# Two-layer trunk mixing attention, gated linear attention and gMLP with modulation

A Trainium2 kernel in Tile, and a series of changes to it. Each change is traced through the code, then its result is given.

The kernel keeps features on the partitions and tokens on the columns, and projects activations chunk by chunk into PSUM. Weights are loaded on the sync queue into two `wraw` slots and split into `hi` and `lo` parts; `mm_k` sums three products of weight and activation parts. Generator tasks for heads, GLA, gMLP and the modulation vectors are advanced between matmuls by a modelled clock `self.now`, which fixes the order of the instructions in the code. Scratch space comes from an arena whose slices are handed out by `take`, singly or through a `Ring`, so a slice is reused by code order. The framework tracks every read and write of a tile in that order and places the semaphores between the engines.

## The inputs

The reference program's inputs, by name, type and shape:

~~~text
x_prompt: float32 [1, 128, 2048]
x_sample: float32 [1, 512, 2048]
cache_attn_k: float32 [1, 1, 128, 2, 128]
cache_attn_v: float32 [1, 1, 128, 2, 128]
state_gla: float32 [1, 1, 2, 4, 128, 256]
cache_na_k: float32 [1, 1, 128, 8, 128]
cache_na_v: float32 [1, 1, 128, 8, 128]
c: float32 [1, 2048]
c_ctx: float32 [2048]
ada_w: float32 [2, 2048, 6144]
ada_b: float32 [2, 6144]
norm_g: float32 [2, 2048]
w_in_even: float32 [1, 2048, 5664]
w_in_odd: float32 [1, 2048, 7168]
w_out: float32 [2, 2048, 2048]
attn_sink: float32 [1, 8]
gla_wg: float32 [1, 2, 16, 512]
gla_bg: float32 [1, 2, 512]
gla_norm_g: float32 [1, 256]
na_bias: float32 [1, 8, 15, 31]
gmlp_norm_g: float32 [1, 1024]
gmlp_ws: float32 [1, 4, 128, 128]
gmlp_b: float32 [1, 4, 128]
final_norm_g: float32 [2048]
~~~

## The kernel

This version passes the check below. Parts that the changes do not touch are left out, as marked.

~~~python
from contextlib import ExitStack
import numpy as np
import concourse.bass as bass
import concourse.tile as tile
from concourse import mybir
from concourse.masks import make_identity
F32 = mybir.dt.float32
F32R = mybir.dt.float32r
BF16 = mybir.dt.bfloat16
U32 = mybir.dt.uint32
AF = mybir.ActivationFunctionType
ALU = mybir.AluOpType
AX = mybir.AxisListType
PSUM = bass.MemoryType.PSUM
D = 2048
KT = D // 128
NCTX = 128
NLAT = 512
T = NCTX + NLAT
HT = T // 2
NEG = -1e30
SC = 128 ** -0.5
ACTSET = "natural_log_exp_and_others"
WAIT = -1
class Trunk:
    def __init__(self, tc, d, es):
        self.tc, self.nc, self.d, self.es = tc, tc.nc, d, es
        self.n = 0
        self.now = 0.0
        self.tasks = []
        self.low = None
# ... lines 32 to 35 left out
        self.per = es.enter_context(tc.tile_pool(name="per", bufs=1))
        self.sml = es.enter_context(tc.tile_pool(name="sml", bufs=6))
        self.wp = es.enter_context(tc.tile_pool(name="wp", bufs=3))
        self.ps = es.enter_context(tc.tile_pool(name="ps", bufs=4, space=PSUM))
        self.ah = self.P([128, KT, 2 + T], "acth", F32R)
        self.al = self.P([128, KT, 2 + T], "actl", F32R)
        self.Y = self.P([128, KT, T], "Y")
        self.rstd = self.P([128, T], "rstd")
        self.adas = self.P([128, 512 + 4 * 256 + 256], "adas")
        def const(name, shape, dt=F32, src=None):
            t = self.P(shape, "c_" + name, dt)
            nc.scalar.dma_start(t, d[name] if src is None else src)
            return t
        self.cT = const("cT", [128, KT, 2])
        self.sel = const("sel", [128, 2])
        self.adab = const("ada_bT", [128, 2, 48])
        self.ng = const("norm_gT", [128, 2, KT])
        self.fg = const("final_gT", [128, KT])
        self.bg_g = const("gla_bgT", [128, 2, 4])
        self.gn = const("gla_gT", [128, 2])
# ... lines 56 to 61 left out
        self.ones = self.P([128, 128], "ones")
        nc.gpsimd.memset(self.ones, 1.0)
        self.b1 = self.P([128, 2, 16], "b1")
        nc.gpsimd.tensor_scalar(self.b1, self.adab[:, :, 16:32], 1.0, None, ALU.add)
# ... lines 66 to 68 left out
    def P(self, shape, name, dt=F32):
        return self.per.tile(shape, dt, tag=name, name=name)
    def t(self, pool, shape, tag, dt=F32, bufs=None):
        self.n += 1
        kw = {} if bufs is None else {"bufs": bufs}
        return pool.tile(shape, dt, tag=tag, name=f"{tag}{self.n}", **kw)
    def s(self, tag, w=1):
        return self.t(self.sml, [128, w], tag)
    def pj(self):
        return self.t(self.ps, [128, 512], "pj")
    def sm(self):
        return self.t(self.ps, [128, 512], "sm")
    def arena(self, slots):
        pool = self.tc.tile_pool(name=f"ar{self.n}", bufs=1)
        self.n += 1
        self.ar_pool = pool
        p = pool.__enter__()
        self.ar = self.t(p, [128, int(slots * T)], "arena")
        self.ar_at = 0
    def close_arena(self):
        self.ar_pool.__exit__(None, None, None)
    def take(self, w=T, n=None):
        def one():
            a = self.ar_at
            self.ar_at += w
            assert self.ar_at <= self.ar.shape[1], (self.ar_at, self.ar.shape)
            return self.ar[:, a : a + w]
        return one() if n is None else Ring([one() for _ in range(n)])
    def mm(self, out, lhsT, rhs, start=True, stop=True):
        n = 1
        for x in out.shape[1:]:
            n *= x
        r = lhsT.dtype == F32R
        cyc = n if r and n >= 256 else max(4 * n, 512)
        self.now += cyc / 2400.0
        self.nc.tensor.matmul(out, lhsT, rhs, start=start, stop=stop)
    def tr(self, out, in_):
        self.now += 0.213
        k = in_.shape[0]
        self.nc.tensor.transpose(out, in_, self.ident[:k, :k])
    def spawn(self, gen, delay=0.0, first=False):
        item = [self.now + delay, gen]
        if first:
            self.tasks.insert(0, item)
        else:
            self.tasks.append(item)
    def advance(self, item):
        try:
            w = next(item[1])
        except StopIteration:
            self.tasks.remove(item)
            return True
        item[0] = self.now + (0.3 if w == WAIT else w or 0.0)
        return w != WAIT
# ... lines 123 to 134 left out
    def need(self, *flags):
        for f in flags:
            guard = 0
            while f not in self.flags:
                assert self.tasks or self.low, ("nothing left to reach", f)
                self.now += 0.4
                self.stall += 0.4
                self.tick(4)
                guard += 1
                assert guard < 5000, f
    def wait(self, *flags):
        while any(f not in self.flags for f in flags):
            yield WAIT
    def act(self, out, in_, f, **kw):
        nc = self.nc
        if f in (AF.Exp, AF.Ln):
            if self.actset != "e":
                nc.scalar.preload_act_table_set(ACTSET)
                self.actset = "e"
        elif f == AF.Silu:
            self.actset = "s"
        nc.scalar.activation(out, in_, f, **kw)
    def wstart(self, chunks):
        self.chunks = chunks
        self.wq = [(c, g) for g in range(2) for c in range(4)]
        self.wq += [(c, g) for c in range(4, len(chunks)) for g in range(2)]
        self.wraw, self.wsp = 0, 0
        self.raws, self.parts = {}, {}
        self.wpools = [[self.wp, None, 3, "w", range(len(chunks))]]
        self.wfree_at = self.wload_at = 0.0
        self.whold = {}
        self.wtime = {}
    def wload(self):
        i = self.wraw
        if i >= len(self.wq):
            return
        c, g = self.wq[i]
        w, M = self.chunks[c][0:2]
        raw = self.t(self.wp, [128, 8, 128], "wraw", bufs=2)
        if M != 128:
            raw = raw.rearrange("p a b -> p (a b)")[:, : 8 * M].rearrange("p (a b) -> p a b", b=M)
        self.nc.sync.dma_start(raw, w[:, 8 * g : 8 * g + 8, :])
        self.raws[i] = raw
        self.wtime[i] = self.now + 4.0
        self.wraw += 1
    def wpump(self, force=False):
        nc = self.nc
        i = self.wsp
        if self.wraw < i + 2 and self.now >= self.wload_at:
            self.wload()
        if i >= len(self.wq) or (not force and self.now < max(self.wfree_at, self.wtime.get(i, self.now + 1))):
            return False
        c, g = self.wq[i]
        pool = next((p for p in reversed(self.wpools) if p[2] > 0 and c in p[4]), None)
        if pool is None:
            return False
        while self.wraw <= i:
            self.wload()
        M = self.chunks[c][1]
        pool[2] -= 1
        raw = self.raws.pop(i)
        hl = []
        for nm in ("hi", "lo"):
            x = self.t(pool[0], [128, 8, 128], pool[3] + nm, F32R, pool[1])
            if M != 128:
                x = x.rearrange("p a b -> p (a b)")[:, : 8 * M].rearrange("p (a b) -> p a b", b=M)
            hl.append(x)
        nc.scalar.activation(hl[0], raw, AF.Copy)
        nc.gpsimd.tensor_tensor(hl[1], raw, hl[0].bitcast(F32), ALU.subtract)
        self.parts[(c, g)] = hl
        self.whold[(c, g)] = pool
        self.wsp += 1
        self.wfree_at = self.now + 2.4
        self.wload_at = self.now + (0.0 if force else 3.6)
        return True
    def wget(self, c, g):
        while (c, g) not in self.parts:
            assert self.wpump(force=True), ("no room for weights", c, g)
        return self.parts[(c, g)]
    def wdone(self, c, g):
        self.whold.pop((c, g))[2] += 1
        del self.parts[(c, g)]
        self.wfree_at = max(self.wfree_at, self.now + 0.8)
    def cols(self, half, shift):
        if half == 0:
            return slice(0 if shift else 2, 2 + HT)
        return slice(2 + HT, 2 + T)
    def mm_k(self, c, k, outs):
        w, M, shift = self.chunks[c][0:3]
        hi, lo = (x[:, k % 8, :] for x in self.wget(c, k // 8))
        first, last = k == 0, k == KT - 1
        for a, b, st, sp in ((hi, self.ah, first, False), (hi, self.al, False, False), (lo, self.ah, False, last)):
            for p, half in outs:
                cs = self.cols(half, shift)
                self.mm(p[:M, : cs.stop - cs.start], a, b[:, k, cs], start=st, stop=sp)
# ... lines 230 to 249 left out
    def pair(self, c, after=None):
        for half in range(2):
            for i in (c, c + 1):
                if half == 0 and self.chunks[i][3]:
                    self.chunks[i][3]()
                self.half_chunk(i, half, half == 1)
            if after:
                self.spawn(after(half), first=True)
    def lin(self, dst, scale=1.0, perm=False, then=None):
# ... lines 259 to 261 left out
        def evac(pa, pb):
            M = dst.shape[0]
# ... lines 264 to 305 left out
    def rsqrt(self, out, x, t):
        nc = self.nc
        self.act(out, x, AF.Ln)
        self.act(out, out, AF.Exp, scale=-0.5)
        nc.vector.tensor_tensor(t, out, out, ALU.mult)
        nc.vector.tensor_tensor(t, t, x, ALU.mult)
        nc.vector.tensor_scalar(t, t, -0.5, 1.5, ALU.mult, ALU.add)
        nc.vector.tensor_tensor(out, out, t, ALU.mult)
    def rstd_half(self, ssq, half, x, t):
        c = slice(half * HT, half * HT + HT)
        p = self.sm()
        self.mm(p[:, :HT], self.ones, ssq[:, c])
        self.nc.vector.tensor_scalar(x[:, :HT], p[:, :HT], 1.0 / D, 1e-6, ALU.mult, ALU.add)
        yield
        self.rsqrt(self.rstd[:, c], x[:, :HT], t[:, :HT])
        yield
    def ssq_add(self, ssq, x, k, sq, c=slice(0, T)):
        nc = self.nc
        if k == 0:
            nc.scalar.activation(ssq[:, c], x[:, c], AF.Square)
        else:
            nc.scalar.activation(sq[:, c], x[:, c], AF.Square)
            nc.gpsimd.tensor_tensor(ssq[:, c], ssq[:, c], sq[:, c], ALU.add)
    def act_mod(self, l, k, x, t0, t1):
        nc = self.nc
        A = self.A[l]
        for c, a, b in ((0, t0, min(t1, NCTX)), (1, max(t0, NCTX), t1)):
            if a >= b:
                continue
            h = self.ah[:, k, 2 + a : 2 + b]
            nc.scalar.activation(h, x[:, a:b], AF.Copy, scale=A[:, k, c : c + 1])
            nc.vector.scalar_tensor_tensor(
                self.al[:, k, 2 + a : 2 + b], x[:, a:b], A[:, k, c : c + 1], h.bitcast(F32), ALU.mult, ALU.subtract
            )
    def act_plain(self, k, half):
        nc = self.nc
        a, b = half * HT, half * HT + HT
        h = self.ah[:, k, 2 + a : 2 + b]
        nc.scalar.activation(h, self.Y[:, k, a:b], AF.Copy)
        nc.vector.tensor_tensor(self.al[:, k, 2 + a : 2 + b], self.Y[:, k, a:b], h.bitcast(F32), ALU.subtract)
    def ada_task(self, jobs, pace):
        nc = self.nc
        cq = self.adas[:, 0:512].rearrange("p (a b) -> p a b", b=256)
        raws = [self.adas[:, 512 + 256 * i : 768 + 256 * i] for i in range(4)]
        junk = [self.adas[:, 1536 + 128 * i : 1664 + 128 * i].bitcast(BF16) for i in range(2)]
        for name, w, tiles, finish in jobs:
            part = self.part[name]
            for q in range(8):
                cs = slice(256 * q, 256 * q + 256)
                nc.sync.dma_start(cq, self.d["crow_s"][:, cs].partition_broadcast(128))
                def load(f):
                    if f < tiles:
                        nc.sync.dma_start(raws[f % 4], w[f, :, cs])
                for f in range(4):
                    load(f)
                yield 4.0
                for f in range(tiles):
                    if f:
                        load(f + 3)
                    for c in range(2):
                        acc = part[:, f, c : c + 1]
                        nc.vector.tensor_tensor_reduce(
                            junk[c], raws[f % 4], cq[:, c, :], 1.0, 0.0 if q == 0 else acc, ALU.mult, ALU.add, acc
                        )
                    yield pace
            finish()
            self.flags.add("ada_" + name)
            yield
    def fin_gate(self, l, part):
        for c in range(2):
            self.nc.vector.tensor_tensor(self.G[l][:, :, c], part[:, :, c], self.adab[:, l, 32:48], ALU.add)
    def fin_scale(self, l, part):
        nc = self.nc
        for c in range(2):
            nc.vector.tensor_tensor(self.A[l][:, :, c], part[:, :, c], self.b1[:, l, :], ALU.add)
            nc.vector.tensor_tensor(self.A[l][:, :, c], self.A[l][:, :, c], self.ng[:, l, :], ALU.mult)
    def fin_shift(self, l, part):
        nc = self.nc
        for c in range(2):
            nc.vector.tensor_tensor(part[:, :, c], part[:, :, c], self.adab[:, l, 0:16], ALU.add)
        nc.scalar.activation(self.ah[:, :, 0:2], part, AF.Copy)
        nc.vector.tensor_tensor(self.al[:, :, 0:2], part, self.ah[:, :, 0:2].bitcast(F32), ALU.subtract)
    def start(self):
        nc, d, tc, Y = self.nc, self.d, self.tc, self.Y
        crow = self.P([32, 128], "crow")
        nc.sync.dma_start(crow, d["crow"].rearrange("a (b c) -> (a b) c", c=128))
        self.act(self.cT, self.cT, AF.Silu)
        self.act(crow, crow, AF.Silu)
        nc.scalar.dma_start(d["crow_s"].rearrange("a (b c) -> (a b) c", c=128), crow)
        with tc.tile_pool(name="su", bufs=1) as su:
            self.wpools.append([su, 4, 4, "su", range(4)])
            cond = self.t(su, [128, KT, 32], "cond")
            nc.gpsimd.memset(cond, 0.0)
            nc.vector.tensor_copy(cond[:, :, 0:2], self.cT)
            ssq = self.t(su, [128, T], "ssq")
            sq, rt = self.adas[:, 0:T], self.adas[:, T : T + HT]
            rows = [self.adas[:, 1024 + 256 * i : 1280 + 256 * i] for i in range(2)]
            ring = Y[:, 4:16, :].rearrange("p a b -> p (a b)")
            raws = [ring[:, 1024 * i : 1024 * i + 1024].rearrange("p (a b) -> p a b", b=256) for i in range(7)]
            xs = [Y[:, i, :] for i in range(4)]
            def load(j):
                if j < 4 * KT:
                    f, q = j // 4, j % 4
                    nc.sync.dma_start(raws[j % 7], d["ada0"][f, :, 4 * q : 4 * q + 4, :])
            def load_x(f):
                if f < KT:
                    nc.sync.dma_start(xs[f % 4], d["xT"][:, f, :])
            banks = [[self.pj(), self.pj()], [self.pj(), self.pj()], [self.sm(), self.sm()], [self.sm()]]
            pm = self.sm()
            def mod(f):
                for kt in range(KT):
                    j = kt % 4
                    nc.tensor.matmul(
                        pm[32 * j : 32 * j + 32, 0:256],
                        cond[:, kt, :],
                        raws[(4 * f + kt // 4) % 7][:, kt % 4, :],
                        start=(kt < 4),
                        stop=(kt >= 12),
                    )
                    if kt % 4 == 3:
                        load(4 * f + kt // 4 + 7)
                self.now += 3.2
                nc.scalar.activation(rows[f % 2], pm[:, 0:256], AF.Copy)
            def tile_(f):
                self.mm(pm[:, 0:2], rows[f % 2][:, 0:128], self.sel)
                self.mm(pm[:, 2:4], rows[f % 2][:, 128:256], self.sel)
                nc.vector.tensor_scalar(
                    self.A[0][:, f, :], pm[:, 2:4], self.b1[:, 0, f : f + 1], self.ng[:, 0, f : f + 1], ALU.add, ALU.mult
                )
                sh = self.s("sh", 2)
                nc.vector.tensor_scalar(sh, pm[:, 0:2], self.adab[:, 0, f : f + 1], None, ALU.add)
                nc.scalar.activation(self.ah[:, f, 0:2], sh, AF.Copy)
                nc.vector.tensor_tensor(self.al[:, f, 0:2], sh, self.ah[:, f, 0:2].bitcast(F32), ALU.subtract)
                self.act_mod(0, f, xs[f % 4], 0, T)
                self.ssq_add(ssq, xs[f % 4], f, sq)
            def lead_k(k, cs):
                for c in cs:
                    self.mm_k(c, k, [(p, i) for i, p in enumerate(banks[c])])
                    if k % 8 == 7 and c < 3:
                        self.wdone(c, k // 8)
            for j in range(4):
                load(j)
            load_x(0)
            self.wload()
            load(4)
            load(5)
            self.wload()
            load(6)
            load_x(1)
            load_x(2)
            for f in range(KT):
                mod(f)
                if f:
                    lead_k(f - 1, (0, 1))
                else:
                    self.wpump(force=True)
                    self.wpump(force=True)
                tile_(f)
                load_x(f + 3)
                if f:
                    lead_k(f - 1, (2, 3))
                if f == 0:
                    self.wpump(force=True)
                    self.wpump(force=True)
                if f in (3, 4, 5, 9):
                    self.wpump(force=True)
            lead_k(KT - 1, (0, 1, 2, 3))
            for half in range(2):
                for _ in self.rstd_half(ssq, half, sq, rt):
                    pass
            for c in range(3):
                self.chunks[c][4](*banks[c])
            self.chunks[3][4](banks[3][0], None)
            self.half_chunk(3, 1, True)
            self.wpools.pop()
        self.actset = "s"
    def rope(self, q, sw):
        nc = self.nc
        s = slice(NCTX, T)
        for i, j in ((0, 1), (1, 0), (2, 3), (3, 2)):
            nc.sync.dma_start(sw[32 * i : 32 * i + 32, :], q[32 * j : 32 * j + 32, s])
        nc.vector.tensor_tensor(q[:, s], q[:, s], self.cos, ALU.mult)
        yield 4.5
        nc.vector.tensor_tensor(sw, sw, self.sin, ALU.mult)
        yield 1.2
        nc.vector.tensor_tensor(q[:, s], q[:, s], sw, ALU.add)
        yield 0.8
    def tok_major(self, src, dst):
        nc = self.nc
        p = self.sm()
# ... lines 496 to 501 left out
    def soft1(self, p, ps, mask, w, sinkcol):
        nc = self.nc
        mx, nm, den = self.s("mx"), self.s("nm"), self.s("den")
        nc.vector.tensor_tensor_reduce(p[:, :w], ps[:, :w], mask, 1.0, NEG, ALU.add, ALU.max, mx)
        if sinkcol is not None:
            nc.vector.tensor_scalar(nm, mx, sinkcol, -1.0, ALU.max, ALU.mult)
        else:
            nc.vector.tensor_scalar(nm, mx, -1.0, None, ALU.mult)
        self.act(p[:, :w], p[:, :w], AF.Exp, bias=nm, accum_out=den)
        es = None
        if sinkcol is not None:
            es = self.s("es")
            self.act(es, nm, AF.Exp, bias=sinkcol)
        return p[:, :w], den, es
    def soft2(self, p, den, es):
        nc = self.nc
        if es is not None:
            nc.vector.tensor_tensor(den, den, es, ALU.add)
        nc.vector.reciprocal(den, den)
        nc.vector.tensor_scalar(p, p, den, None, ALU.mult)
    def blocks(self, n, s1, s3, lag=3, gap=0.8):
        st = {}
        for t in range(n + lag):
            if 0 <= t - lag < n:
                s3(t - lag)
            if 0 <= t - 1 < n:
                self.soft2(*st[t - 1])
            if t < n:
                st[t] = s1(t)
            yield gap
    def even_head(self, h, q, k, vtok, sw, flag):
        nc = self.nc
        kv = h // 4
        sk = self.sink[:, h : h + 1]
        Yh = self.Y[:, h, :]
        yield from self.rope(q, sw)
        yield from self.wait(f"k{kv}", f"v{kv}")
        pT, ps4 = self.pT, {}
        info = {}
        def s1(t):
            p = self.pring.next()
            ps = self.sm()
            if t == 0:
                self.mm(ps[:, 0:128], q[:, 0:NCTX], k[:, 0:NCTX])
                info[t] = p
                return self.soft1(p, ps, self.emask[:, 128:256], 128, sk)
            b = t - 1
            qs = q[:, NCTX + 128 * b : NCTX + 128 * b + 128]
            c, kb = 0, {}
            if b > 0:
                self.mm(ps[:, 0:128], qs, k[:, NCTX + 128 * (b - 1) : NCTX + 128 * b])
                kb[b - 1] = 0
                c = 128
            self.mm(ps[:, c : c + 128], qs, self.ckT[:, kv, :])
            cc = c
            c += 128
            n2 = min(b + 2, 4) - b
            self.mm(ps[:, c : c + 128 * n2], qs, k[:, NCTX + 128 * b : NCTX + 128 * (b + n2)])
            for i in range(n2):
                kb[b + i] = c + 128 * i
            w = c + 128 * n2
            info[t] = (p, kb, cc)
            return self.soft1(p, ps, self.emask[:, 128:512] if b == 0 else self.emask[:, 0:w], w, sk)
        def s3(t):
            pt = self.sm()
            if t == 0:
                p = info[0]
                self.tr(pt[:, 0:128], p[:, 0:128])
                nc.vector.tensor_copy(p[:, 128:256], pt[:, 0:128])
                return
            p, kb, cc = info[t]
            b = t - 1
            j0, nb = min(kb), len(kb)
            for i in range(nb):
                self.tr(pt[:, 128 * i : 128 * i + 128], p[:, kb[j0 + i] : kb[j0 + i] + 128])
            self.tr(pt[:, 128 * nb : 128 * nb + 128], p[:, cc : cc + 128])
            base = j0 * 384 + (b - j0 + 1) * 128
            o = pT[:, base : base + 256 * nb].rearrange("p (a b) -> p a b", b=256)[:, :, 0:128]
            nc.vector.tensor_copy(o, pt[:, 0 : 128 * nb].rearrange("p (a b) -> p a b", b=128))
            nc.scalar.activation(pT[:, 1536 + 128 * b : 1664 + 128 * b], pt[:, 128 * nb : 128 * nb + 128], AF.Copy)
            if t == 1:
                po = self.sm()
                self.mm(po[:, 0:128], vtok[:, 0, :], info[0][:, 128:256])
                nc.scalar.activation(Yh[:, 0:NCTX], po[:, 0:128], AF.Copy)
        yield from self.blocks(5, s1, s3, 3, 2.0)
        self.flags.add(flag)
        yield 1.0
        po = self.sm()
        self.mm(po, self.cv[:, kv, :], pT[:, 1536:2048], stop=False)
        for j in range(4):
            b0, b1 = max(j - 1, 0), min(j + 2, 4)
            o0 = j * 384 + (b0 - j + 1) * 128
            self.mm(
# ... lines 595 to 599 left out
    def gla_elem(self, h, q, k):
        nc = self.nc
        v5 = lambda a: a.rearrange("p (a b) -> p a b", b=128)
        L = self.L
        if h:
            yield from self.wait(f"gla_free{h - 1}")
        self.etot = {}
        nc.sync.dma_start(L["wg"][0:32, :], self.d["gla_wgp"][:, h])
        yield 2.5
        for dr in (1, 0):
# ... lines 610 to 621 left out
            yield 1.6
            nc.vector.tensor_tensor(g, g, e, ALU.subtract)
            s = 1 if dr == 0 else -1
            nc.vector.tensor_tensor_scan(b128[:, ::s], L["scanm"], g[:, ::s], 0.0, ALU.mult, ALU.add)
            mid = 63 if dr == 0 else 64
            end = 127 if dr == 0 else 0
            b5 = v5(b128)
            yield
            etot = self.etot[dr] = self.s(f"etot{dr}", 5)
            self.act(etot, b5[:, :, end], AF.Exp, scale=1.0 / 16)
            e = L["gt"].next()
            nc.vector.tensor_tensor(v5(e), b5[:, :, end : end + 1].to_broadcast([128, 5, 128]), b5, ALU.subtract)
            e3 = L["gt"].next()
            self.act(e3, b128, AF.Exp, scale=1.0 / 16)
            yield
            self.act(e, e, AF.Exp, scale=1.0 / 16)
            nc.vector.tensor_tensor(L["Qp"][dr], q, e3, ALU.mult)
            g = L["gt"].next()
            nc.vector.tensor_tensor(v5(g), b5, b5[:, :, mid : mid + 1].to_broadcast([128, 5, 128]), ALU.subtract)
            yield 0.8
            nc.vector.tensor_tensor(L["KS"][dr], k, e, ALU.mult)
            e4 = L["gt"].next()
            self.act(e4, g, AF.Exp, scale=1.0 / 16)
            yield 0.8
            self.act(g, g, AF.Exp, scale=-1.0 / 16)
            nc.vector.tensor_tensor(L["QI"][dr], q, e4, ALU.mult)
            yield 0.8
            nc.vector.tensor_tensor(L["KI"][dr], k, g, ALU.mult)
            yield
        self.flags.add(f"gla_elem{h}")
        yield
    def gla_pe(self, h, etot):
        nc, d, L, Y = self.nc, self.d, self.L, self.Y
        v, At, O, Sb = L["vtok"], L["At"], L["O"], L["Sb"]
        c = lambda sc: slice(128 * sc, 128 * sc + 128)
        yield from self.wait(f"gla_elem{h}", f"gla_v{h}")
        etot = dict(self.etot)
        KS, KI, QI, Qp = L["KS"], L["KI"], L["QI"], L["Qp"]
        nc.sync.dma_start(Sb[:, 3, :], d["state_gla"][1, h])
        S = L["Sf"].next()
        nc.sync.dma_start(S, d["state_gla"][0, h])
        pb = self.sm()
        pa = self.sm()
        for i in range(4):
            self.tr(pa[:, c(i)], KS[1][:, c(i)])
        self.tr(pb[:, 0:128], KS[1][:, c(4)])
        self.tr(pb[:, 128:256], KS[0][:, c(4)])
        nc.scalar.activation(KS[1][:, 0:512], pa, AF.Copy)
        nc.scalar.activation(KS[1][:, 512:640], pb[:, 0:128], AF.Copy)
        nc.scalar.activation(KS[0][:, 512:640], pb[:, 128:256], AF.Copy)
# ... lines 672 to 695 left out
        yield
        def states(dr, order):
            out = {}
            for i, sc in enumerate(order):
# ... lines 700 to 715 left out
        def next_state(S, sc):
            S2 = L["Sf"].next()
            nc.vector.scalar_tensor_tensor(S2, S, etot[0][:, sc : sc + 1], p[sc], ALU.mult, ALU.add)
            return S2
# ... lines 720 to 747 left out
        sq, sq2 = L["gt"].next(), L["gt"].next()
        nc.scalar.activation(sq, O[:, 0, :], AF.Square)
        nc.vector.tensor_tensor(sq2, O[:, 1, :], O[:, 1, :], ALU.mult)
        yield 0.8
        nc.vector.tensor_tensor(sq, sq, sq2, ALU.add)
        yield 1.6
        rs = L["gt"].next()
        for half in range(2):
            cs = slice(half * HT, half * HT + HT)
            ps = self.sm()
            self.mm(ps[:, :HT], self.ones, sq[:, cs])
            nc.vector.tensor_scalar(sq[:, cs], ps[:, :HT], 1.0 / 256, 1e-6, ALU.mult, ALU.add)
        yield
        self.rsqrt(rs, sq, sq2)
        yield 0.8
        for b in range(2):
            y = Y[:, 8 + 2 * h + b, :]
            o = y if h == 3 and b == 1 else O[:, b, :]
            nc.vector.scalar_tensor_tensor(o, O[:, b, :], self.gn[:, b : b + 1], rs, ALU.mult, ALU.mult)
            if o is not y:
                yield from self.wait(f"gp{8 + 2 * h + b}")
                nc.vector.tensor_tensor(y, y, o, ALU.mult)
            yield
        self.flags.add(f"gla_done{h}")
        yield
    def out_evac(self, l, f, xsrc, spill):
        nc = self.nc
        box = {}
        def evac(pa, pb):
            G = self.G[l]
            y = self.Y[:, f, :]
            if pa is not None:
                x = box["x"]
                nc.vector.scalar_tensor_tensor(
# ... lines 782 to 785 left out
                )
                self.ssq_add(self.ssq, y, f, self.sq, slice(0, HT))
            if pb is not None:
                x = box["x"]
                nc.vector.scalar_tensor_tensor(y[:, HT:T], pb[:, 0:HT], G[:, f, 1:2], x[:, HT:T], ALU.mult, ALU.add)
# ... lines 791 to 793 left out
        def pre():
            x = box["x"] = self.xr.next()
            nc.sync.dma_start(x, xsrc[:, f, :])
        return pre, evac
    def na_head(self, h, q, k, vt):
# ... lines 799 to 801 left out
        bm, nk = L["bm"], L["nk"].next()
        nc.sync.dma_start(bm, self.d["na_bias"][h])
        nc.sync.dma_start(nk[:, 0:128], self.d["cache_na_kT"][h])
        nc.sync.dma_start(nk[:, 128:256], self.d["cache_na_v"][h])
        spec = [(0, 3, 0), (1, 4, 320), (3, 4, 320), (5, 3, 704)]
        vk = L["vk"]
# ... lines 808 to 816 left out
            a, e = edges[t]
            self.tr(pv[:64, 128 * i : 128 * i + 128], vl[:, a:e])
        nc.scalar.activation(vk[:64, 512:768], pv[:64, 0:256], AF.Copy)
        vkt = [vk[:64, 512:640], vk[:, 128:256], vk[:, 256:384], vk[:, 384:512], vk[:64, 640:768]]
        self.flags.add(f"nv{h}")
        yield 4.0
        nc.vector.tensor_tensor(bm, bm, L["nmask"], ALU.add)
        pT = L["pT"]
        slot = {(0, 0): 768, (0, 1): 0, (1, 1): 128, (1, 2): 256, (2, 2): 384, (2, 3): 512, (3, 3): 640, (3, 4): 896}
        info = {}
        def s1(t):
            p = info[t] = self.pring.next()
            ps = self.sm()
            if t == 0:
                self.mm(ps[:, 0:128], q[:, 0:NCTX], k[:, 0:NCTX])
                return self.soft1(p, ps, bm[:, 192:320], 128, None)
            g0, n, off = spec[t - 1]
            n *= 64
            qs = ql[:, 128 * (t - 1) : 128 * t]
            self.mm(ps[:, 0:n], qs, kl[:, 64 * g0 : 64 * g0 + n])
            self.mm(ps[:, n : n + 128], qs, nk[:, 0:128])
            return self.soft1(p, ps, bm[:, off : off + n + 128], n + 128, None)
        def s3(t):
            p = info[t]
            pt = self.sm()
            if t == 0:
                self.tr(pt[:, 0:128], p[:, 0:128])
                nc.vector.tensor_copy(p[:, 128:256], pt[:, 0:128])
                return
            b = t - 1
            g0, n, off = spec[b]
            n *= 64
            self.tr(pt[:, 0:128], p[:, n : n + 128])
            for i, j in enumerate((b, b + 1)):
                a, e = edges[j]
                m = e - a
                self.tr(pt[:m, 128 + 128 * i : 256 + 128 * i], p[:, a - 64 * g0 : e - 64 * g0])
                s = slot[(b, j)]
                nc.vector.tensor_copy(pT[:m, s : s + 128], pt[:m, 128 + 128 * i : 256 + 128 * i])
            nc.scalar.activation(pT[:, 1024 + 128 * b : 1152 + 128 * b], pt[:, 0:128], AF.Copy)
            if t == 1:
                po = self.sm()
                self.mm(po[:, 0:128], vk[:, 0:128], info[0][:, 128:256])
                if h < 2:
                    nc.vector.tensor_tensor(Yh[:, 0:NCTX], po[:, 0:128], Yh[:, 0:NCTX], ALU.mult)
                else:
                    nc.scalar.activation(Yh[:, 0:NCTX], po[:, 0:128], AF.Copy)
        yield from self.blocks(5, s1, s3, 2, 3.6)
        self.flags.add(f"nq{h}")
        yield 1.0
        po = self.sm()
        self.mm(po, nk[:, 128:256], pT[:, 1024:1536], stop=False)
        self.mm(po[:, 0:128], vkt[0], pT[:64, 768:896], start=False, stop=False)
        for j in (1, 2, 3):
            self.mm(po[:, 128 * (j - 1) : 128 * (j + 1)], vkt[j], pT[:, 256 * (j - 1) : 256 * j], start=False, stop=False)
        self.mm(po[:, 384:512], vkt[4], pT[:64, 896:1024], start=False, stop=True)
        y4 = Yh[:, NCTX:T].rearrange("p (r g c) -> p g r c", g=8, c=8)
        o4 = po.rearrange("p (g r c) -> p g r c", r=8, c=8)
# ... lines 875 to 880 left out
    def gmlp_v(self, ct, vt, vtok):
        self.tok_major(vt, vtok[:, :, 128 * ct : 128 * ct + 128])
        self.flags.add(f"gv{ct}")
        yield
    def gmlp(self, vtok, spt):
        nc = self.nc
        yield from self.wait(*[f"gv{ct}" for ct in range(8)])
        mv = self.s("mv", 10).rearrange("p (a b) -> p a b", b=2)
        for s in range(5):
# ... lines 890 to 904 left out
        for ct in range(8):
# ... lines 906 to 911 left out
            self.mm(pc[:, 0:128], vtok[:, 0, 128 * ct : 128 * ct + 128], self.wsT[:, g, :])
            t = spt.next()
            nc.vector.scalar_tensor_tensor(
                t[:, NCTX:T].rearrange("p (a b) -> p a b", b=128),
# ... lines 916 to 918 left out
                ALU.mult,
                ALU.add,
            )
            nc.vector.scalar_tensor_tensor(
                t[:, 0:NCTX], pc[:, 0:128], self.mg[:, ct : ct + 1], self.gb[:, g, :], ALU.mult, ALU.add
            )
            nc.vector.tensor_tensor(y, y, t, ALU.mult)
            yield 1.6
        self.flags.add("gmlp")
        yield
    def program(self):
        nc, tc, d, Y = self.nc, self.tc, self.d, self.Y
        d["crow_s"] = nc.dram_tensor("crow_s", [2, D], F32, kind="Internal").ap()
        spill = nc.dram_tensor("x1T_dram", [128, KT, T], F32, kind="Internal").ap()
# ... lines 933 to 936 left out
        def add(w, M, shift, pre, evac):
            seq.append((w, M, shift, pre, evac))
            acts.append(("c", len(seq) - 1))
        def do(f):
            acts.append(("f", f))
        def flag(f):
            return lambda: self.flags.add(f)
        def gp_first(i):
            ev = self.gate(Y[:, i, :], None)
            def evac(pa, pb):
                ev(pa, pb)
                if pb is not None:
                    self.flags.add(f"gp{i}")
            add(wE[28 + i], 128, True, None, evac)
# ... lines 951 to 986 left out
        for h in range(4):
            def elem(x, h=h):
                self.spawn(self.gla_elem(h, L["q"], L["k"]))
            def vt(x, h=h, i=0):
                def work():
                    if h:
                        yield from self.wait(f"gla_free{h - 1}")
                    yield 1.6
                    self.tok_major(x, L["vtok"][:, :, 128 * i : 128 * i + 128])
# ... lines 996 to 1008 left out
        def gate_chunk(w, i, pre=(), ring="gz"):
            box = {}
            def evac(pa, pb):
                if "f" not in box:
                    self.need(*pre)
                    box["f"] = self.gate(Y[:, i, :], L[ring])
                box["f"](pa, pb)
            add(w, 128, True, None, evac)
# ... lines 1017 to 1035 left out
        for kv in range(2):
            def kdone(x, kv=kv):
                L[f"k{kv}"] = x
                nc.sync.dma_start(d["o_ak"][kv], x[:, 0:NCTX])
                def work():
                    yield from self.rope(x, L["sw"].list[0] if kv else L["sw"].next())
                    self.flags.add(f"k{kv}")
                self.spawn(work())
            def vdone(x, kv=kv):
                nc.sync.dma_start(d["o_av"][kv], x[:, 0:NCTX])
                v = L[f"v{kv}"] = L["vtoks"].next().rearrange("p (a b) -> p a b", b=128)
                def work():
                    yield 1.6
                    self.tok_major(x, v)
                    self.flags.add(f"v{kv}")
                    yield
                self.spawn(work())
            add(wE[8 + kv], 128, True, None, lazy("hk", then=kdone))
            add(wE[10 + kv], 128, True, None, lazy("av", then=vdone))
            for h in range(4 * kv, 4 * kv + 4):
                def qdone(x, h=h, kv=kv):
                    sw = L["sw"].list[0] if kv else L["sw"].next()
                    self.spawn(self.even_head(h, x, L[f"k{kv}"], L[f"v{kv}"], sw, f"eq{h}"))
                pre = (f"eq{h - 2}",) if h >= 2 else ()
                add(wE[h], 128, True, None, lazy("hq", SC, pre=pre, then=qdone))
        def open_g0():
            self.need("ya7")
            self.close_arena()
            self.tp = tc.tile_pool(name="tp0", bufs=1)
            self.wpools.append([self.tp.__enter__(), 1, 1, "tp", self.paired])
            self.open_gate()
        def pair_last(after=None):
            b, a = acts.pop(), acts.pop()
            assert a[0] == "c" and b[0] == "c"
            acts.append(("p", (a[1], after)))
        def out_proj(l, xsrc, sp, after):
            for f in range(KT):
                pre, ev = self.out_evac(l, f, xsrc, sp)
                add(wout[l, f], 128, False, pre, ev)
                if f == 1:
                    pair_last()
            pair_last(after)
        def to_y(l, last):
            def after(half):
                for k in range(0, KT, 2):
                    for j in (k, k + 1):
                        self.act_plain(j, half)
                    yield
                self.flags.add(f"y{l}{half}")
                yield
# ... lines 1086 to 1104 left out
        def shift1():
            self.need("ada_1")
            self.fin_shift(1, self.part["1"][:, 0:16, :])
# ... lines 1108 to 1111 left out
            def udone(pa, pb, ev=ev):
                self.need("r10" if pa is not None else "r11")
                ev(pa, pb)
# ... lines 1115 to 1128 left out
            def vdone(x, ct=ct):
                def work():
                    yield 1.6
                    yield from self.gmlp_v(ct, x, L["gvtok"])
                self.spawn(work())
                if ct == 7:
                    self.spawn(self.gmlp(L["gvtok"], L["spt"]))
# ... lines 1136 to 1152 left out
            def qdone(x, h=h):
                L[f"nq{h}"] = x
            def kdone(x, h=h):
                L[f"nk{h}"] = x
                nc.sync.dma_start(d["o_nk"][h], x[:, 0:NCTX])
            def vdone(x, h=h):
                nc.sync.dma_start(d["o_nv"][h], x[:, 0:NCTX])
                self.spawn(self.na_head(h, L[f"nq{h}"], L[f"nk{h}"], x), 1.6)
# ... lines 1161 to 1164 left out
        def open_g1():
            self.need("nh7")
            self.close_arena()
            self.tp = tc.tile_pool(name="tp1", bufs=1)
            self.wpools.append([self.tp.__enter__(), 1, 1, "tp", self.paired])
            self.open_gate()
# ... lines 1171 to 1202 left out
    def open_gate(self):
        L = self.L
        self.arena(12.2)
        L["gz"] = self.take(T, 2)
        self.xr = self.take(T, 3)
        self.ssq, self.sq = self.take(), self.take()
        L["ms"] = [self.take(HT), self.take(HT)]
    def close_gate(self):
        self.close_arena()
        self.wpools.pop()
        self.tp.__exit__(None, None, None)
# ... lines 1214 to 1226 left out
class Ring:
    def __init__(self, items):
        self.list, self.i = items, 0
    def next(self):
        self.i += 1
        return self.list[(self.i - 1) % len(self.list)]
_OUTS = {
# ... lines 1234 to 1283 left out
def _layout(i):
    a = {k: np.asarray(v) for k, v in i.items()}
    def chunks(w):
        n = w.shape[1] // 128
        return w.reshape(KT, 128, n, 128).transpose(2, 1, 0, 3)
    def feat(v):
        n = v.shape[-1] // 128
        return np.moveaxis(v.reshape(v.shape[:-1] + (n, 128)), -1, 0)
# ... lines 1292 to 1340 left out
def trunk_kernel(tc, d):
    with ExitStack() as es:
        Trunk(tc, d, es).program()
def kernel(**inputs):
# ... lines 1345 to 1349 left out
    for k, v in arrays.items():
        d[k] = nc.dram_tensor(k, v.shape, mybir.dt.from_np(v.dtype), kind="ExternalInput").ap()
    for k, s in _OUTS.items():
        d[k] = nc.dram_tensor(k, s, F32, kind="ExternalOutput").ap()
# ... lines 1354 to 1358 left out
~~~

## The check

Each version is built for the chip and then run in the instruction-level simulator with its race detector on. The run must end, and the outputs must be finite and agree with the reference within bounds. A version can fail by a data race (a PSUM bank conflict among them), a semaphore race, a deadlock, NaN or inf, wrong values, a read of memory that it has not written, or a refusal by the build. The simulator fills memory that was never written with NaN and refuses most reads of bytes that still belong to an earlier tile. Tile gives a tile its slot at its first write; tiles of one tag take their slots in the order in which the code first writes them, while other ready work may be reordered; a deadlock over slots is found when the kernel is built.

## Change 1, to the kernel above

~~~diff
--- before.py
+++ after.py
@@ -6,7 +6,6 @@
 from concourse.masks import make_identity
 F32 = mybir.dt.float32
 F32R = mybir.dt.float32r
-BF16 = mybir.dt.bfloat16
 U32 = mybir.dt.uint32
 AF = mybir.ActivationFunctionType
 ALU = mybir.AluOpType
@@ -41,7 +40,7 @@
         self.al = self.P([128, KT, 2 + T], "actl", F32R)
         self.Y = self.P([128, KT, T], "Y")
         self.rstd = self.P([128, T], "rstd")
-        self.adas = self.P([128, 512 + 4 * 256 + 256], "adas")
+        self.adas = self.P([128, 2 * 256 + 4 * 256 + 256], "adas")
         def const(name, shape, dt=F32, src=None):
             t = self.P(shape, "c_" + name, dt)
             nc.scalar.dma_start(t, d[name] if src is None else src)
@@ -161,9 +160,8 @@
         self.wraw, self.wsp = 0, 0
         self.raws, self.parts = {}, {}
         self.wpools = [[self.wp, None, 3, "w", range(len(chunks))]]
-        self.wfree_at = self.wload_at = 0.0
+        self.wfree_at = 0.0
         self.whold = {}
-        self.wtime = {}
     def wload(self):
         i = self.wraw
         if i >= len(self.wq):
@@ -175,14 +173,11 @@
             raw = raw.rearrange("p a b -> p (a b)")[:, : 8 * M].rearrange("p (a b) -> p a b", b=M)
         self.nc.sync.dma_start(raw, w[:, 8 * g : 8 * g + 8, :])
         self.raws[i] = raw
-        self.wtime[i] = self.now + 4.0
         self.wraw += 1
     def wpump(self, force=False):
         nc = self.nc
         i = self.wsp
-        if self.wraw < i + 2 and self.now >= self.wload_at:
-            self.wload()
-        if i >= len(self.wq) or (not force and self.now < max(self.wfree_at, self.wtime.get(i, self.now + 1))):
+        if i >= len(self.wq) or (self.now < self.wfree_at and not force):
             return False
         c, g = self.wq[i]
         pool = next((p for p in reversed(self.wpools) if p[2] > 0 and c in p[4]), None)
@@ -200,12 +195,13 @@
                 x = x.rearrange("p a b -> p (a b)")[:, : 8 * M].rearrange("p (a b) -> p a b", b=M)
             hl.append(x)
         nc.scalar.activation(hl[0], raw, AF.Copy)
-        nc.gpsimd.tensor_tensor(hl[1], raw, hl[0].bitcast(F32), ALU.subtract)
+        nc.vector.tensor_tensor(hl[1], raw, hl[0].bitcast(F32), ALU.subtract)
         self.parts[(c, g)] = hl
         self.whold[(c, g)] = pool
         self.wsp += 1
+        if self.wraw < i + 3:
+            self.wload()
         self.wfree_at = self.now + 2.4
-        self.wload_at = self.now + (0.0 if force else 3.6)
         return True
     def wget(self, c, g):
         while (c, g) not in self.parts:
@@ -322,9 +318,9 @@
     def ssq_add(self, ssq, x, k, sq, c=slice(0, T)):
         nc = self.nc
         if k == 0:
-            nc.scalar.activation(ssq[:, c], x[:, c], AF.Square)
+            nc.gpsimd.tensor_tensor(ssq[:, c], x[:, c], x[:, c], ALU.mult)
         else:
-            nc.scalar.activation(sq[:, c], x[:, c], AF.Square)
+            nc.gpsimd.tensor_tensor(sq[:, c], x[:, c], x[:, c], ALU.mult)
             nc.gpsimd.tensor_tensor(ssq[:, c], ssq[:, c], sq[:, c], ALU.add)
     def act_mod(self, l, k, x, t0, t1):
         nc = self.nc
@@ -347,7 +343,7 @@
         nc = self.nc
         cq = self.adas[:, 0:512].rearrange("p (a b) -> p a b", b=256)
         raws = [self.adas[:, 512 + 256 * i : 768 + 256 * i] for i in range(4)]
-        junk = [self.adas[:, 1536 + 128 * i : 1664 + 128 * i].bitcast(BF16) for i in range(2)]
+        junk = self.adas[:, 1536:1792]
         for name, w, tiles, finish in jobs:
             part = self.part[name]
             for q in range(8):
@@ -356,16 +352,15 @@
                 def load(f):
                     if f < tiles:
                         nc.sync.dma_start(raws[f % 4], w[f, :, cs])
-                for f in range(4):
+                for f in range(3):
                     load(f)
                 yield 4.0
                 for f in range(tiles):
-                    if f:
-                        load(f + 3)
+                    load(f + 3)
                     for c in range(2):
                         acc = part[:, f, c : c + 1]
                         nc.vector.tensor_tensor_reduce(
-                            junk[c], raws[f % 4], cq[:, c, :], 1.0, 0.0 if q == 0 else acc, ALU.mult, ALU.add, acc
+                            junk, raws[f % 4], cq[:, c, :], 1.0, 0.0 if q == 0 else acc, ALU.mult, ALU.add, acc
                         )
                     yield pace
             finish()
@@ -486,7 +481,7 @@
             nc.sync.dma_start(sw[32 * i : 32 * i + 32, :], q[32 * j : 32 * j + 32, s])
         nc.vector.tensor_tensor(q[:, s], q[:, s], self.cos, ALU.mult)
         yield 4.5
-        nc.vector.tensor_tensor(sw, sw, self.sin, ALU.mult)
+        nc.gpsimd.tensor_tensor(sw, sw, self.sin, ALU.mult)
         yield 1.2
         nc.vector.tensor_tensor(q[:, s], q[:, s], sw, ALU.add)
         yield 0.8
@@ -583,7 +578,7 @@
                 po = self.sm()
                 self.mm(po[:, 0:128], vtok[:, 0, :], info[0][:, 128:256])
                 nc.scalar.activation(Yh[:, 0:NCTX], po[:, 0:128], AF.Copy)
-        yield from self.blocks(5, s1, s3, 3, 2.0)
+        yield from self.blocks(5, s1, s3)
         self.flags.add(flag)
         yield 1.0
         po = self.sm()
@@ -639,14 +634,14 @@
             g = L["gt"].next()
             nc.vector.tensor_tensor(v5(g), b5, b5[:, :, mid : mid + 1].to_broadcast([128, 5, 128]), ALU.subtract)
             yield 0.8
-            nc.vector.tensor_tensor(L["KS"][dr], k, e, ALU.mult)
+            nc.gpsimd.tensor_tensor(L["KS"][dr], k, e, ALU.mult)
             e4 = L["gt"].next()
             self.act(e4, g, AF.Exp, scale=1.0 / 16)
             yield 0.8
             self.act(g, g, AF.Exp, scale=-1.0 / 16)
             nc.vector.tensor_tensor(L["QI"][dr], q, e4, ALU.mult)
             yield 0.8
-            nc.vector.tensor_tensor(L["KI"][dr], k, g, ALU.mult)
+            nc.gpsimd.tensor_tensor(L["KI"][dr], k, g, ALU.mult)
             yield
         self.flags.add(f"gla_elem{h}")
         yield
@@ -766,7 +761,7 @@
             nc.vector.scalar_tensor_tensor(o, O[:, b, :], self.gn[:, b : b + 1], rs, ALU.mult, ALU.mult)
             if o is not y:
                 yield from self.wait(f"gp{8 + 2 * h + b}")
-                nc.vector.tensor_tensor(y, y, o, ALU.mult)
+                nc.gpsimd.tensor_tensor(y, y, o, ALU.mult)
             yield
         self.flags.add(f"gla_done{h}")
         yield
~~~

This change moves weight residuals, squares and several products between VectorE, ScalarE and GpSimd, prefetches weights after each split, uses one fp32 `junk`, and changes `ada_task` loading and `even_head` pacing. Two things are to be checked: whether each `wload` after a split finds a `wraw` slot whose earlier tile has been read, and whether `load(f + 3)` only overwrites a `raws` entry whose reductions are done.

`wload` takes `wraw` tiles with `bufs=2`, and `start` calls it twice before the first `wpump`, so `self.wraw` is 2 when `i` is 0. After each split, `if self.wraw < i + 3:` raises `self.wraw` to at most `i + 3`, while tiles 0 to `i` are split. At most tiles `i + 1` and `i + 2` are unread. Tile `i + 2` takes the slot of tile `i`, whose readers, the ScalarE copy and the VectorE subtract, are written above the load. Each load waits only for earlier code.

In `ada_task` three loads fill entries 0 to 2. `load(f + 3)` writes entry `(f + 3) % 4`, that of tile `f - 1`, whose two reductions were written one trip earlier. At `f = 0` the task's readers of entry 3, if any, belong to an earlier `q` or job and also precede it.

`junk` covers columns 1536 to 1791 of the 1792 in `adas`; both reductions write it on VectorE and nothing reads it. The moved products keep their operands and their place in the code, so the tracked dependencies follow them to GpSimd.

Verdict: it passes the check.

Result: the version passed the check.

## Change 2, on top of change 1

This one passes the check and is taken as given; a later change starts from it.

~~~diff
--- before.py
+++ after.py
@@ -815,7 +815,7 @@
         vkt = [vk[:64, 512:640], vk[:, 128:256], vk[:, 256:384], vk[:, 384:512], vk[:64, 640:768]]
         self.flags.add(f"nv{h}")
         yield 4.0
-        nc.vector.tensor_tensor(bm, bm, L["nmask"], ALU.add)
+        nc.gpsimd.tensor_tensor(bm, bm, L["nmask"], ALU.add)
         pT = L["pT"]
         slot = {(0, 0): 768, (0, 1): 0, (1, 1): 128, (1, 2): 256, (2, 2): 384, (2, 3): 512, (3, 3): 640, (3, 4): 896}
         info = {}
@@ -856,7 +856,7 @@
                     nc.vector.tensor_tensor(Yh[:, 0:NCTX], po[:, 0:128], Yh[:, 0:NCTX], ALU.mult)
                 else:
                     nc.scalar.activation(Yh[:, 0:NCTX], po[:, 0:128], AF.Copy)
-        yield from self.blocks(5, s1, s3, 2, 3.6)
+        yield from self.blocks(5, s1, s3)
         self.flags.add(f"nq{h}")
         yield 1.0
         po = self.sm()
@@ -917,7 +917,7 @@
             nc.vector.scalar_tensor_tensor(
                 t[:, 0:NCTX], pc[:, 0:128], self.mg[:, ct : ct + 1], self.gb[:, g, :], ALU.mult, ALU.add
             )
-            nc.vector.tensor_tensor(y, y, t, ALU.mult)
+            nc.gpsimd.tensor_tensor(y, y, t, ALU.mult)
             yield 1.6
         self.flags.add("gmlp")
         yield
~~~

## Change 3, to the kernel above

~~~diff
--- before.py
+++ after.py
@@ -204,8 +204,9 @@
         self.parts[(c, g)] = hl
         self.whold[(c, g)] = pool
         self.wsp += 1
+        if self.wraw < i + 3:
+            self.wload()
         self.wfree_at = self.now + 2.4
-        self.wload_at = self.now + (0.0 if force else 3.6)
         return True
     def wget(self, c, g):
         while (c, g) not in self.parts:
@@ -322,9 +323,9 @@
     def ssq_add(self, ssq, x, k, sq, c=slice(0, T)):
         nc = self.nc
         if k == 0:
-            nc.scalar.activation(ssq[:, c], x[:, c], AF.Square)
+            nc.gpsimd.tensor_tensor(ssq[:, c], x[:, c], x[:, c], ALU.mult)
         else:
-            nc.scalar.activation(sq[:, c], x[:, c], AF.Square)
+            nc.gpsimd.tensor_tensor(sq[:, c], x[:, c], x[:, c], ALU.mult)
             nc.gpsimd.tensor_tensor(ssq[:, c], ssq[:, c], sq[:, c], ALU.add)
     def act_mod(self, l, k, x, t0, t1):
         nc = self.nc
@@ -583,7 +584,7 @@
                 po = self.sm()
                 self.mm(po[:, 0:128], vtok[:, 0, :], info[0][:, 128:256])
                 nc.scalar.activation(Yh[:, 0:NCTX], po[:, 0:128], AF.Copy)
-        yield from self.blocks(5, s1, s3, 3, 2.0)
+        yield from self.blocks(5, s1, s3)
         self.flags.add(flag)
         yield 1.0
         po = self.sm()
@@ -639,14 +640,14 @@
             g = L["gt"].next()
             nc.vector.tensor_tensor(v5(g), b5, b5[:, :, mid : mid + 1].to_broadcast([128, 5, 128]), ALU.subtract)
             yield 0.8
-            nc.vector.tensor_tensor(L["KS"][dr], k, e, ALU.mult)
+            nc.gpsimd.tensor_tensor(L["KS"][dr], k, e, ALU.mult)
             e4 = L["gt"].next()
             self.act(e4, g, AF.Exp, scale=1.0 / 16)
             yield 0.8
             self.act(g, g, AF.Exp, scale=-1.0 / 16)
             nc.vector.tensor_tensor(L["QI"][dr], q, e4, ALU.mult)
             yield 0.8
-            nc.vector.tensor_tensor(L["KI"][dr], k, g, ALU.mult)
+            nc.gpsimd.tensor_tensor(L["KI"][dr], k, g, ALU.mult)
             yield
         self.flags.add(f"gla_elem{h}")
         yield
@@ -766,7 +767,7 @@
             nc.vector.scalar_tensor_tensor(o, O[:, b, :], self.gn[:, b : b + 1], rs, ALU.mult, ALU.mult)
             if o is not y:
                 yield from self.wait(f"gp{8 + 2 * h + b}")
-                nc.vector.tensor_tensor(y, y, o, ALU.mult)
+                nc.gpsimd.tensor_tensor(y, y, o, ALU.mult)
             yield
         self.flags.add(f"gla_done{h}")
         yield
~~~

This change adds a weight load after each split in place of the `wload_at` update, moves squares and GLA products to GpSimd, and shortens the `even_head` gap. Two things are to be checked: whether the two `wload` sites under an `if` in `wpump` together never need more than the two `wraw` slots, and whether `L["gt"]` entries are reused only after GpSimd has read them for `KS` and `KI`.

`wraw` has `bufs=2`, and `self.wload_at` now stays 0.0, so the first site loads whenever `self.wraw < i + 2`. It leaves at most tiles `i` and `i + 1` unread, and tile `i + 1` takes the slot of tile `i - 1`, already split. The second site runs after tile `i` is split, and `self.wraw < i + 3` leaves at most `i + 1` and `i + 2`. Tile `i + 2` takes the slot of tile `i`, whose ScalarE and GpSimd readers are written above it. Two slots are enough at both sites.

In `gla_elem`, `e`, `e3` and `g` are taken before the `KS` product, and `e4` before the `KI` product. No `next()` call is added or moved; only the engine of the products changes. A write that reuses their slice after a product waits for GpSimd's read.

`v5(e)` has five blocks of 128, so `k` has 640 columns, while `pj` and `sm` give 512. The operands are in SBUF, as the Trainium skill's page "PSUM — Partial Sum Buffer" demands of GpSimd.

Verdict: it passes the check.

Result: the version passed the check.

## Change 4, on top of change 2

~~~diff
--- before.py
+++ after.py
@@ -155,11 +155,10 @@
         nc.scalar.activation(out, in_, f, **kw)
     def wstart(self, chunks):
         self.chunks = chunks
-        self.wq = [(c, g) for g in range(2) for c in range(4)]
-        self.wq += [(c, g) for c in range(4, len(chunks)) for g in range(2)]
+        self.wq = [(c, g) for c in range(len(chunks)) for g in range(2)]
         self.wraw, self.wsp = 0, 0
         self.raws, self.parts = {}, {}
-        self.wpools = [[self.wp, None, 3, "w", range(len(chunks))]]
+        self.wpools = [[self.wp, None, 3, "w"]]
         self.wfree_at = 0.0
         self.whold = {}
     def wload(self):
@@ -180,7 +179,7 @@
         if i >= len(self.wq) or (self.now < self.wfree_at and not force):
             return False
         c, g = self.wq[i]
-        pool = next((p for p in reversed(self.wpools) if p[2] > 0 and c in p[4]), None)
+        pool = next((p for p in reversed(self.wpools) if p[2] > 0 and (p[3] != "tp" or c in self.paired)), None)
         if pool is None:
             return False
         while self.wraw <= i:
@@ -388,7 +387,7 @@
         self.act(crow, crow, AF.Silu)
         nc.scalar.dma_start(d["crow_s"].rearrange("a (b c) -> (a b) c", c=128), crow)
         with tc.tile_pool(name="su", bufs=1) as su:
-            self.wpools.append([su, 4, 4, "su", range(4)])
+            self.wpools.append([su, 4, 4, "su"])
             cond = self.t(su, [128, KT, 32], "cond")
             nc.gpsimd.memset(cond, 0.0)
             nc.vector.tensor_copy(cond[:, :, 0:2], self.cT)
@@ -398,13 +397,13 @@
             ring = Y[:, 4:16, :].rearrange("p a b -> p (a b)")
             raws = [ring[:, 1024 * i : 1024 * i + 1024].rearrange("p (a b) -> p a b", b=256) for i in range(7)]
             xs = [Y[:, i, :] for i in range(4)]
-            def load(j):
-                if j < 4 * KT:
-                    f, q = j // 4, j % 4
-                    nc.sync.dma_start(raws[j % 7], d["ada0"][f, :, 4 * q : 4 * q + 4, :])
-            def load_x(f):
-                if f < KT:
-                    nc.sync.dma_start(xs[f % 4], d["xT"][:, f, :])
+            def load(f):
+                if f >= KT:
+                    return
+                for q in range(4):
+                    nc.sync.dma_start(raws[(4 * f + q) % 7], d["ada0"][f, :, 4 * q : 4 * q + 4, :])
+                nc.sync.dma_start(xs[f % 4], d["xT"][:, f, :])
+            lead = 4
             banks = [[self.pj(), self.pj()], [self.pj(), self.pj()], [self.sm(), self.sm()], [self.sm()]]
             pm = self.sm()
             def mod(f):
@@ -417,8 +416,6 @@
                         start=(kt < 4),
                         stop=(kt >= 12),
                     )
-                    if kt % 4 == 3:
-                        load(4 * f + kt // 4 + 7)
                 self.now += 3.2
                 nc.scalar.activation(rows[f % 2], pm[:, 0:256], AF.Copy)
             def tile_(f):
@@ -438,31 +435,20 @@
                     self.mm_k(c, k, [(p, i) for i, p in enumerate(banks[c])])
                     if k % 8 == 7 and c < 3:
                         self.wdone(c, k // 8)
-            for j in range(4):
-                load(j)
-            load_x(0)
-            self.wload()
-            load(4)
-            load(5)
-            self.wload()
-            load(6)
-            load_x(1)
-            load_x(2)
+            load(0)
             for f in range(KT):
+                if f >= 1:
+                    lead_w = 2 if f < 4 else 0
+                    for _ in range(lead_w):
+                        self.wpump(force=True)
+                load(f + 1)
                 mod(f)
                 if f:
                     lead_k(f - 1, (0, 1))
-                else:
-                    self.wpump(force=True)
-                    self.wpump(force=True)
                 tile_(f)
-                load_x(f + 3)
                 if f:
                     lead_k(f - 1, (2, 3))
-                if f == 0:
-                    self.wpump(force=True)
-                    self.wpump(force=True)
-                if f in (3, 4, 5, 9):
+                if f == 9 or f == 12:
                     self.wpump(force=True)
             lead_k(KT - 1, (0, 1, 2, 3))
             for half in range(2):
@@ -517,12 +503,12 @@
     def blocks(self, n, s1, s3, lag=3, gap=0.8):
         st = {}
         for t in range(n + lag):
+            if t < n:
+                st[t] = s1(t)
+            if 0 <= t - 1 < n:
+                self.soft2(*st[t - 1])
             if 0 <= t - lag < n:
                 s3(t - lag)
-            if 0 <= t - 1 < n:
-                self.soft2(*st[t - 1])
-            if t < n:
-                st[t] = s1(t)
             yield gap
     def even_head(self, h, q, k, vtok, sw, flag):
         nc = self.nc
@@ -1057,7 +1043,7 @@
             self.need("ya7")
             self.close_arena()
             self.tp = tc.tile_pool(name="tp0", bufs=1)
-            self.wpools.append([self.tp.__enter__(), 1, 1, "tp", self.paired])
+            self.wpools.append([self.tp.__enter__(), 1, 1, "tp"])
             self.open_gate()
         def pair_last(after=None):
             b, a = acts.pop(), acts.pop()
~~~

This change queues weights chunk by chunk, drops pool chunk ranges, issues each tile's `start` loads together before `mod(f)`, and reorders `blocks`. Two things are to be checked: whether `load(f + 1)` leaves all four quarters that `mod(f)` reads intact in the seven-entry `raws`, and whether every weight that `wpump` places in `su` is used before that pool closes.

`raws` has 7 entries, and quarter `q` of tile `f` lies in entry `(4 * f + q) % 7`. `load(0)` fills entries 0 to 3. In trip 0 `load(f + 1)` stands before `mod(f)` and fills entries 4, 5, 6 and 0. In general `4 * (f + 1) + 3` is `4 * f + 7`, so the last quarter of tile `f + 1` replaces the first quarter of tile `f` before `mod(f)` reads it. The semaphores enforce this code order, so there is no race: for `kt` 0 to 3 the matmuls take finite weights of the wrong tile and quarter. This happens for `f` 0 to 14.

For `su`, forced pumps at `f = 1` put `(0, 0)` to `(1, 1)` there and fill `wp` with the next three. At `f = 9`, with two `su` places returned, `(3, 1)` and then `(4, 0)` enter `su`. `(4, 0)` is used after the pool closes.

`pm` feeds `self.A[0]` and the shift columns of `ah` and `al`, which the layer 0 projections read, so the wrong modulation spreads to every output.

Verdict: it gives wrong values.

Result: the version gave wrong values.

~~~text
output 0 (1, 128, 2048): relative error 6.204e-01 (under 2e-2 is asked for); farthest at (0, 123, 1433): -3.164736270904541 for 4.127629280090332
output 1 (1, 512, 2048): relative error 6.044e-01 (under 2e-2 is asked for); farthest at (0, 194, 336): 1.1683063507080078 for -4.795144081115723
output 2 (1, 1, 128, 2, 128): relative error 2.633e-01 (under 2e-2 is asked for); farthest at (0, 0, 2, 0, 90): -0.5778806209564209 for 0.6473468542098999
output 3 (1, 1, 128, 2, 128): relative error 2.580e-01 (under 2e-2 is asked for); farthest at (0, 0, 108, 1, 17): -0.8019450902938843 for 0.5307613015174866
output 4 (1, 1, 2, 4, 128, 256): relative error 5.311e-01 (under 2e-2 is asked for); farthest at (0, 0, 0, 1, 124, 107): 13.131439208984375 for 32.61390686035156
[cut]
~~~
